# A change to a kernel

A Trainium2 kernel in raw Bass. Each change is traced through the code before it is run; then its result is given, and at the end why.

## The inputs

From the reference program:

~~~python
D_MODEL = 1024
BATCH = 1
SEQ = 256
DEPTH = 2
N_A = DEPTH // 2
N_B = DEPTH - N_A
CONV_W = 3
N_HEADS = 8
HEAD_DIM = D_MODEL // N_HEADS
BLOCK = 256
TOPK = 3
Q_CHUNK = 32
ROT_DIM = HEAD_DIM // 4
ROPE_THETA = 500000.0
MEM_LEN = 256
MEM_HEADS = 4
MEM_HEAD_DIM = D_MODEL // MEM_HEADS
D_FF = ((8 * D_MODEL + 3 * 256 - 1) // (3 * 256)) * 256
EPS = 1e-6
DEPTH_2 = 1
DN_HEADS = 8
DN_HEAD_DIM = 128
DN_WIDTH = DN_HEADS * DN_HEAD_DIM
CONV_K = 5
CHUNK = 64
MLA_HEADS = 8
Q_LORA = 512
KV_LORA = 256
NOPE_DIM = 128
ROPE_DIM = 64
V_DIM = 128
QK_DIM = NOPE_DIM + ROPE_DIM
MLA_WIDTH = MLA_HEADS * V_DIM
ROPE_THETA_2 = 10000.0
Q_BLOCK = 128
N_EXPERTS = 16
CAPACITY_FACTOR = 2
D_EXPERT = 1024
N_BRANCHES = 2
N_MOD = 6
IN_SPLITS = (3 * DN_WIDTH,
             DN_WIDTH,
             2 * DN_HEADS,
             2 * DN_HEADS,
             Q_LORA,
             KV_LORA,
             ROPE_DIM,
             N_BRANCHES * D_MODEL)
N_IN = sum(IN_SPLITS)
def setup_inputs(seed=0):
    out = dict(first_inputs(seed))
    for name, value in second_inputs(seed + 1).items():
        if name != "x":
            out[name + "_2"] = value
    return out
def setup_inputs(seed=0):
    import zlib
    import numpy as np
    out = dict(_drawn_inputs(seed))
    spreads = {}
    factors = {'norm_mem': 8.0,
     'norm_memkv': 8.0,
     'norm_ffn': 3.278,
     'norm_final': 2.714,
     'kv_norm': 8.0,
     'b_mod_2': 4.165,
     'g_mix_2': 5.612,
     'a_log_2': 2.745,
     'dn_o_gain_2': 8.0,
     'q_gain_2': 8.0,
     'w_uq_2': 3.131,
     'kv_gain_2': 8.0,
     'g_ffn_2': 5.005}
    for name, (base, spread) in spreads.items():
        noise = np.random.default_rng([zlib.crc32(name.encode()), seed]).standard_normal(out[name].shape)
        drawn = base * np.exp(spread * noise) if base else spread * noise
        out[name] = __import__('jax').numpy.asarray(drawn.astype(out[name].dtype))
    for name, factor in factors.items():
        out[name] = (out[name] * factor).astype(out[name].dtype)
    return out
~~~

## The kernel

This version passes the check below. Parts that the changes do not touch are left out, as marked.

~~~python
import math
import concourse.bass as bass
import numpy as np
from concourse import mybir
ALU = mybir.AluOpType
ACT = mybir.ActivationFunctionType
F32 = mybir.dt.float32
F32R = mybir.dt.float32r
I32 = mybir.dt.int32
AX_X = mybir.AxisListType.X
P = 128
EPS = 1e-6
RING = 4
# ... lines 14 to 16 left out
BANK = 512
SEQ = 256
D = 1024
KT = D // P
TT = SEQ // P
# ... lines 22 to 31 left out
N_EXP = 16
CAP = 2 * SEQ // N_EXP
# ... lines 34 to 38 left out
class Queue:
# ... lines 40 to 42 left out
    def do(self, fn, *after):
        self.n += 1
        def run(e):
            for sem, value in after:
                e.wait_ge(sem, value)
            fn(e).then_inc(self.sem, 1)
        self.ops.append(run)
        return (self.sem, self.n)
    def raw(self, fn):
        self.ops.append(fn)
# ... lines 53 to 59 left out
    def link_but_one(self, ins, last=False):
# ... lines 61 to 64 left out
def build(nc, A, out):
    sbuf_at = {}
    top = [0]
    def place(name, shape, dt, offset=None):
        size = 4 * int(np.prod(shape[1:]))
        if offset is None:
            offset = top[0]
            top[0] += (size + 31) // 32 * 32
        sbuf_at[name] = offset
        return nc.alloc_sbuf_tensor_at(name, list(shape), dt, offset=BASE + offset)
    BASE = (nc.sbuf_base + 63) // 64 * 64
    S = {n: nc.alloc_semaphore(n) for n in (
        "pe_done", "act_done", "dve_done", "pool_done", "sp_done",
        "pe_chain", "act_chain", "dve_chain", "pool_chain",
        "hi_ready", "lo_ready", "chunk_used", "act_evac", "dve_evac")}
    raw_in = [nc.alloc_semaphore(f"raw_in{s}") for s in range(RING)]
    pe = Queue(S["pe_done"], S["pe_chain"])
    act = Queue(S["act_done"], S["act_chain"])
# ... lines 83 to 91 stand in the diff
    side = [place(f"w_mod{s}", [P, 2, D], F32) for s in range(RING)]
    ident = place("ident", [P, P], F32)
    ones = place("ones", [P, P], F32)
    vcol = place("vcol", [P, 256], F32)
    small = place("small", [P, 192], F32)
    neg_half = place("neg_half", [P, 4], F32)
    eps = place("eps", [P, 4], F32)
    swap1 = place("swap1", [ROT, ROT], F32)
    rope1 = place("rope1", [ROT, 2, SEQ], F32)
    rope2 = place("rope2", [P, 2, SEQ], F32)
    x = place("x", [P, TT, D], F32)
    h_hi = place("h_hi", [P, KT, SEQ], F32R)
    h_lo = place("h_lo", [P, KT, SEQ], F32R)
    xn = place("xn", [P, TT, D], F32)
# ... lines 106 to 109 left out
    class Stream:
# ... lines 111 to 114 left out
        bank = 0
# ... lines 116 to 123 left out
    def finish(rows_done, rows):
        stored = nc.alloc_semaphore("stored")
        waits = [all_used(), dve_evacs(), act_evacs(), (S["pool_done"], pool.n)]
        def store(e):
            for t_ in range(TT):
                for w in rows_done[t_]:
                    e.wait_ge(*w)
                e.dma_start(out[0][t_ * P:(t_ + 1) * P, :], rows[:, t_, :]).then_inc(stored, 16)
            for w in waits:
                e.wait_ge(*w)
            e.wait_ge(stored, 16 * TT)
        sp.raw(store)
        with nc.Block() as block:
            for engine, queue in ((block.tensor, pe), (block.scalar, act), (block.vector, dve),
                                  (block.gpsimd, pool), (block.sync, sp)):
                def run(e, queue=queue):
                    for op in queue.ops:
                        op(e)
                engine(run)
# ... lines 143 to 177 left out
    def hi_split(e, m, slot):
# ... lines 179 to 183 left out
        e.activation(whi[slot][:, 0:w], raw[slot][:, 0:w], ACT.Copy).then_inc(S["hi_ready"], 1)
# ... lines 185 to 195 left out
    def gemm(n, source, pe_chunk, act_chunk=None, dve_chunk=None, ready=(), act_ready=(),
# ... lines 197 to 203 left out
        b0 = st.bank if bank0 is None else bank0
        st.bank = (b0 + n) % RING
# ... lines 206 to 235 left out
        def runner(split, chunk, waits, sem, evbase, links, chain):
            def run(e):
                def one(c, u):
                    splits(e, c, u, split)
                    if chunk is not None:
                        if isinstance(c, int) and c == 0:
                            for s_, v_ in waits:
                                e.wait_ge(s_, v_)
# ... lines 244 to 247 left out
                if chunk is not None and n >= 2 * RING:
                    for s_, v_ in waits:
                        e.wait_ge(s_, v_)
# ... lines 251 to 270 left out
        st.bank = (bk + 1) % RING
# ... lines 272 to 406 left out
    for n_, k_ in VROWS:
# ... lines 408 to 413 left out
    misc = nc.alloc_semaphore("vectors_in")
    mix_in = nc.alloc_semaphore("first_gain_in")
    x_in = nc.alloc_semaphore("x_in")
    pos_in = nc.alloc_semaphore("positions_in")
# ... lines 418 to 425 left out
    def load_vectors(e):
        for n_, k_ in VROWS[1:]:
# ... lines 428 to 434 left out
        for j, nm in enumerate(("positions", "positions_2")):
            e.dma_start(pos_i[:, j, :], A[nm].broadcast_to((P, SEQ))).then_inc(pos_in, 16)
    MISC = (misc, 16 * (len(VROWS) + 1))
    t_ones = pool.do(lambda e: e.memset(ones[:, :], 1.0))
    t_nh = pool.do(lambda e: e.memset(neg_half[:, :], -0.5))
# ... lines 440 to 453 left out
    for n_ in range(4):
        dve.raw(lambda e, n_=n_: e.memset(small[:, 164 + n_:165 + n_], 0.0).then_inc(S["chunk_used"], 1))
    act.do(lambda e: e.activation(small[:, 160:161], neg_half[:, 0:1], ACT.Square), t_nh)
    for n_ in range(4):
        dve.raw(lambda e, n_=n_: e.memset(small[:, 179 + n_:180 + n_], 0.0).then_inc(S["act_evac"], 1))
        dve.raw(lambda e, n_=n_: e.memset(small[:, 168 + n_:169 + n_], 0.0).then_inc(S["dve_evac"], 1))
        dve.raw(lambda e, n_=n_: e.memset(small[:, 172 + n_:173 + n_], 0.0).then_inc(S["lo_ready"], 1))
# ... lines 461 to 464 left out
    def rstd_rows(src, ready, width, half=None, by_act=False):
# ... lines 466 to 471 left out
        b_ = act.do(lambda e: e.activation(xn[:, 1, 0:width], src[:, 1, :], ACT.Square,
                                           accum_out=ss[:, 1:2]), *(half or ready))
# ... lines 474 to 484 left out
    def norm_rows(src, ready, half=None, by_act=False):
# ... lines 486 to 502 left out
    def split_features(toks, gain, free, into=None, behind=None):
# ... lines 504 to 545 left out
    def norm_to_features(src, ready, gain, free, vector=None):
        rows = norm_rows(src, ready)
# ... lines 548 to 551 left out
    def attention(heads, kts, scale, score, v, pbuf, ptbuf, ready, causal=None, free=(), vector=None, beside=None, behind=None, ahead=None):
# ... lines 553 to 556 left out
        def scores(h):
            b = h % 2
            w = list(ready) + ([xfree[b]] if xfree[b] else []) + ([t_soft[h - 2]] if h >= 2 else [])
            tok = None
            for t_ in range(TT):
                tok = pe.do(lambda e, h=h, t_=t_, b=b: score(e, h, t_, X[b][:, t_ * SEQ:t_ * SEQ + keys_of[t_]]), *w)
                w = []
            return tok
        def softmax(h, ts):
# ... lines 566 to 582 left out
            for t_ in range(TT):
                te = act.do(lambda e, t_=t_, n=keys_of[t_]: e.activation(
                    p3[:, t_, 0:n], src[:, t_, 0:n], ACT.Exp, bias=nb[:, t_:t_ + 1], scale=scale,
                    accum_out=den[:, t_:t_ + 1]), t, *wfree)
# ... lines 587 to 592 left out
        def turn(h, tp):
            b = h % 2
            w = [tp] + ([xfree[2]] if xfree[2] else []) + [t_id]
            for m in range(2):
                for t_ in range(first_q[m] // P, TT):
                    tok = pe.do(lambda e, m=m, t_=t_, b=b: e.transpose(
# ... lines 599 to 613 left out
        def values(h, tc):
            w = [tc] + ([xfree[3]] if xfree[3] else [])
            for d in range(kts):
                for m in range(2):
                    f0 = (h * kts + d) * P
                    tok = pe.do(lambda e, d=d, m=m, f0=f0, q=first_q[m]: e.matmul(
# ... lines 620 to 631 left out
        ts = scores(0)
        tp = softmax(0, ts)
        for h in range(heads):
            if h + 1 < heads:
                ts = scores(h + 1)
# ... lines 637 to 680 left out
    mod_used = nc.alloc_semaphore("mod_used")
    side_in = [nc.alloc_semaphore(f"mod_in{s}") for s in range(RING)]
# ... lines 683 to 685 left out
    def mod_load(v_, j):
        n_ = MOD_ORDER.index(v_)
        def load(e):
            if n_:
                e.wait_ge(mod_used, 4 * (n_ - 1) + j + 1)
            e.dma_start(side[j][:, :, :], A["w_mod_2"][0].rearrange("(k p) n -> p k n", p=P)
                        [:, 2 * j:2 * j + 2, v_ * D:(v_ + 1) * D]).then_inc(side_in[j], 16)
        return load
    def modulate(v_, j):
        n_ = MOD_ORDER.index(v_)
# ... lines 696 to 715 left out
    mem_in = nc.alloc_semaphore("mem_in")
# ... lines 717 to 719 left out
    for t_ in range(TT):
# ... lines 721 to 734 left out
    rows = norm_rows(x, [(x_in, 16)])
# ... lines 736 to 757 left out
    gemm(4, cols(W), fm_chunk(h_hi, h_lo), act_chunk=copy_bc(0), ready=[th])
# ... lines 759 to 801 left out
    for j, (tab, n_) in enumerate(((rope1, ROT), (rope2, P))):
# ... lines 803 to 805 left out
    def mem_attention(l, features, into, key, vector):
        W = A["mem_w_kv"][l]
        x_ready = dve_evacs()
        rows = norm_rows(x, [x_ready])
# ... lines 810 to 830 left out
    def ffn(l, prepare=None, between=None, after_bank=None):
# ... lines 832 to 849 left out
        gemm(FT, source, fm_chunk(h_hi, h_lo), act_chunk=act_silu, dve_chunk=dve_gate, dve_links=2,
             ready=[tx], act_ready=[tx], dve_ready=[tx], beside={5: load_late} if l else None)
# ... lines 852 to 857 left out
        for b in DOWN_BANKS:
            t_, hf = b // 2, b % 2
            xs = x[:, t_, hf * BANK:(hf + 1) * BANK]
            tok = dve.do(lambda e, b=b, xs=xs: e.tensor_tensor(xs, xs, G[b][:, :], ALU.add), done[b])
# ... lines 862 to 864 left out
            if b == 3:
                half = [tok]
        return tok, half, extra
    DOWN_BANKS = (2, 3, 0, 1)
    down_bank = nc.alloc_semaphore("down_bank")
# ... lines 870 to 918 left out
    def rope_fm(buf, tiles, tab, swap, rows, ready, tmp, first=0, between=None):
# ... lines 920 to 941 left out
    rows = norm_rows(x, [tx], tx1)
# ... lines 943 to 956 left out
    rows = norm_rows(mem, [(mem_in, 16), t1])
# ... lines 958 to 991 left out
    gt = place("gt", [P, 2, D], F32, offset=F0)
# ... lines 993 to 999 left out
    gt_in, gfin_in = nc.alloc_semaphore("gt_in"), nc.alloc_semaphore("gfin_in")
    columns_in = nc.alloc_semaphore("feature_columns_in")
    def load_late(e):
        for w in mem_done:
            e.wait_ge(*w)
        for j, v_ in enumerate((2, 5)):
            e.dma_start(gtb[:, j, :], A["b_mod_2"][:, v_ * D:(v_ + 1) * D].broadcast_to((P, D))).then_inc(gt_in, 16)
        for dst, v_ in ((bpair[:, 0:8], A["b_mod_2"][:, 3 * D:4 * D]), (bpair[:, 8:16], A["b_mod_2"][:, 4 * D:5 * D]), (xgain, A["g_ffn_2"])):
            e.dma_start(dst, v_.rearrange("a (p k) -> (a p) k", k=KT)).then_inc(columns_in, 16)
        e.dma_start(gfin[:, :], A["norm_final"].rearrange("(a d) -> a d", a=1).broadcast_to((P, D))).then_inc(gfin_in, 16)
        for j, nm in enumerate(("a_log_2", "dt_bias_2")):
            e.dma_start(dtb[:, j, :], A[nm].rearrange("a b c -> a (b c)").broadcast_to((P, 16))).then_inc(gfin_in, 16)
    def modulation_prepare():
        after = [all_used(), dve_evacs()]
# ... lines 1014 to 1019 left out
        for j, v_ in enumerate((2, 5)):
# ... lines 1021 to 1028 left out
        for j, (v_, gain) in enumerate(((0, None), (1, "g_mix_2"), (3, None), (4, "g_ffn_2"))):
# ... lines 1030 to 1053 left out
    sums = small[:, 96:104]
# ... lines 1055 to 1089 left out
    for hf in range(2):
# ... lines 1091 to 1098 left out
    for t_ in range(TT):
# ... lines 1100 to 1156 left out
    conv_silu = nc.alloc_semaphore("conv_silu")
# ... lines 1158 to 1234 left out
        cs = slice(64 * b, 64 * b + 64)
# ... lines 1236 to 1259 left out
    for t_ in range(TT):
        tp = pe.do(lambda e, t_=t_: e.transpose(X[2][:, t_ * 96:t_ * 96 + 96], krab[:, t_ * P:(t_ + 1) * P], ident[0:96, 0:96]),
                   t_krab, xfree[2])
# ... lines 1263 to 1275 left out
    def gained_latents(j, k0, k1):
        for k in range(k0, k1):
            g_ = col("q_gain_2", k) if j == 0 else col("kv_gain_2", k - 4)
# ... lines 1279 to 1294 left out
    for t_ in range(TT):
        tp = pe.do(lambda e, t_=t_: e.transpose(X[3][:, t_ * P:(t_ + 1) * P], krT[:, t_, :, :].rearrange("p a n -> p (a n)"), ident[:, :]),
                   t_krT, xfree[3])
# ... lines 1298 to 1318 left out
    rotated_in = [nc.alloc_semaphore(f"rotated_in{c}") for c in range(4)]
# ... lines 1320 to 1366 left out
    tp = pe.do(lambda e: e.matmul(X[2][:, 0:SEQ], swap2[:, :], krr[:, :], start=True, stop=True), t_krr, t_swap2, xfree[2])
# ... lines 1368 to 1370 left out
        cs = slice(64 * b, 64 * b + 64)
        dve.do(lambda e, b=b, cs=cs: e.tensor_tensor(krz[b][cs, :], krr[cs, :], krt[cs, :], ALU.add), t, t_l)
# ... lines 1373 to 1391 left out
    for b in range(2):
        cs = slice(64 * b, 64 * b + 64)
        pool.do(lambda e, b=b, cs=cs: e.memset(blk[cs, cs], 1.0), t)
        pool.do(lambda e, b=b, cs=cs: e.memset(hal[cs, b, :], 1.0), t)
        t2 = pool.do(lambda e, b=b, cs=cs: e.memset(tri[cs, :, cs], 1.0), t)
        pool.do(lambda e, cs=cs: e.affine_select(out=id64[cs, :], in_=id64[cs, :], compare_op=ALU.not_equal,
                                                 fill=1.0, base=0, pattern=[[-1, CH]], channel_multiplier=1), t2)
        pool.do(lambda e, cs=cs: e.affine_select(out=tri[cs, 0, cs], in_=tri[cs, 0, cs], compare_op=ALU.is_ge,
                                                 fill=0.0, base=0, pattern=[[1, CH]], channel_multiplier=-1), t2)
        pool.do(lambda e, cs=cs: e.affine_select(out=tri[cs, 1, cs], in_=tri[cs, 1, cs], compare_op=ALU.is_ge,
                                                 fill=0.0, base=0, pattern=[[-1, CH]], channel_multiplier=1), t2)
# ... lines 1403 to 1407 left out
        for d_ in range(2):
            v_ = msk[cs, 0, d_, :].rearrange("p (n s) -> p n s", s=2)
# ... lines 1410 to 1413 left out
        for l in range(6):
            sz = 2 ** (l + 1)
            v_ = lev[cs, l, :].rearrange("p (n s) -> p n s", s=sz)
# ... lines 1417 to 1432 left out
    def gates():
# ... lines 1434 to 1436 left out
        t1 = dve.do(lambda e: e.tensor_tensor(s2, s2, s1, ALU.min), t1)
# ... lines 1438 to 1445 left out
        t1 = dve.do(lambda e: e.scalar_tensor_tensor(out=s1, in0=s1, scalar=0.0, in1=s2, op0=ALU.max, op1=ALU.add), t1, t)
        t1 = dve.do(lambda e: e.scalar_tensor_tensor(out=gg, in0=s1, scalar=-1.0, in1=dtb[:, 0:1, :].broadcast_to((P, TT, 16)),
# ... lines 1448 to 1451 left out
        for t_ in range(TT):
# ... lines 1453 to 1470 left out
        for kind, g_ in enumerate((be, eg)):
# ... lines 1472 to 1485 left out
    class Group:
# ... lines 1487 to 1519 left out
        def decays(self, bk, bfree, *free):
# ... lines 1521 to 1530 left out
            def spread(n_, buf):
                for t_ in range(TT):
                    R[(n_, t_)] = pe.do(lambda e, t_=t_, buf=buf: e.matmul(
                        bk[t_][:, :], blk[:, :], buf[:, t_, :, :].rearrange("p s j -> p (s j)"), start=True, stop=True),
                        diag[(n_, t_)], *bfree[t_])
# ... lines 1536 to 1567 left out
        def masks(self, bk, bfree, *free):
# ... lines 1569 to 1571 left out
            for n_, other in enumerate((kf, qf)):
                w = [self.t_unit, *bfree[n_]]
                for t_ in range(TT):
                    for h in range(4):
                        for b in range(2):
                            cs = slice(t_ * P + 64 * b, t_ * P + 64 * b + 64)
                            o_ = t_ * 256 + h * 64
# ... lines 1579 to 1605 left out
        def inverse(self, bk, bfree, turn_bank, hooks, scaled_free, *free):
# ... lines 1607 to 1618 left out
            def small_mm(out_bank, lhs, rhs, *w):
                for s_ in range(NS):
                    for b in range(2):
                        cs = slice(64 * b, 64 * b + 64)
                        tok = pe.do(lambda e, cs=cs, s_=s_: e.matmul(out_bank[cs, s_ * 64:s_ * 64 + 64], lhs[cs, s_, :],
# ... lines 1624 to 1650 left out
            def scaled_keys(turned, t_):
                from_, store, b, tp = turned[t_]
                for d_ in range(2):
                    for h in range(4):
                        s_ = d_ * 8 + self.h0 + h
                        tok = act.do(lambda e, d_=d_, h=h, s_=s_: e.activation(
# ... lines 1657 to 1660 left out
            def scaled_keys_dve(turned, t_):
                from_, store, b, tp = turned[t_]
                for d_ in range(2):
                    gv = streams(ek, self.h0)[:, t_, d_, :].rearrange("p (h a) -> p h a", a=1).broadcast_to((P, 4, P))
                    tok = dve.do(lambda e, d_=d_, gv=gv: e.tensor_tensor(
# ... lines 1666 to 1669 left out
            def scaled_values(turned, t_):
                from_, store, b, tp = turned[t_]
                for c in (2 * t_, 2 * t_ + 1):
                    cs = slice(64 * (c % 2), 64 * (c % 2) + 64)
                    for d_ in range(2):
                        step = 3 - c if d_ else c
                        gv = streams(beta, self.h0)[cs, t_, d_, :].rearrange("p (h a) -> p h a", a=1).broadcast_to((64, 4, P))
                        tok = dve.do(lambda e, cs=cs, step=step, gv=gv: e.tensor_tensor(
# ... lines 1678 to 1707 left out
        def recur(self, bk, bfree, *free):
# ... lines 1709 to 1716 left out
            for step in range(4):
                way = [(d_, *place_of(d_, step)) for d_ in range(2)]
                dst = early[:, step, :, :] if step < 2 else o_late[step - 2][:, :, :]
                if step:
# ... lines 1721 to 1732 left out
                    if step < 3:
                        for d_, t_, b, cs, tok_ in way:
                            for h in range(4):
                                g_ = t_ * 16 + d_ * 8 + h0 + h
# ... lines 1737 to 1893 left out
        st.bank = (b + 1) % RING
# ... lines 1895 to 1920 left out
        for n_ in range(3):
# ... lines 1922 to 2046 left out
    def dn_part(e, dst, slot, ks, ts=range(TT)):
# ... lines 2048 to 2080 left out
    def dn_chunk(c, ts=range(TT)):
        return lambda e, c_, u, slot: dn_part(e, G[u], slot, range(4, 8) if c < 2 else range(8), ts)
    def merge(c):
        def chunk(e, c_, u, ch):
            if c:
                e.wait_ge(S["dve_evac"], ev_m + c)
            cs = slice(c * 256, (c + 1) * 256)
# ... lines 2088 to 2090 left out
    def turn_columns(src, c, bk, *w):
        for kk in range(2):
            for t_ in range(TT):
                tp = pe.do(lambda e, kk=kk, t_=t_: e.transpose(
                    bk[:, kk * SEQ + t_ * P:kk * SEQ + (t_ + 1) * P],
                    src[:, t_, (2 * c + kk) * P:(2 * c + kk + 1) * P], ident[:, :]), *w)
# ... lines 2097 to 2099 left out
    def merged_features(c, t_in):
        tp = turn_columns(merged, c, X[c], t_in, xfree[c])
        x3 = X[c][:, :].rearrange("p (k t) -> p k t", k=2)
        dsl = slice(2 * c, 2 * c + 2)
        th = act.do(lambda e: e.activation(h_hi[:, dsl, :], x3, ACT.Copy), tp)
        tl = dve.do(lambda e: e.tensor_tensor(h_lo[:, dsl, :], x3, h_hi[:, dsl, :].bitcast(F32), ALU.subtract), th)
# ... lines 2106 to 2110 left out
    rw_in = nc.alloc_semaphore("router_in")
    cE, m8, sm, iot = small[:, 64:80], small[0:N_EXP, 80:88], small[:, 88:96].rearrange("p (a t) -> p a t", a=4), small[:, 96:128]
    by_k = lambda v_: mcol[:, v_, :].rearrange("p (k a) -> p k a", a=1).broadcast_to((P, KT, N_EXP))
    zr = place("zr", [N_EXP, SEQ], F32, offset=sbuf_at["rope2"])
# ... lines 2115 to 2123 left out
        tp = pe.do(lambda e: e.matmul(X[3][:, 0:N_EXP], ones[:, :], aff[:, 0, 0, :], start=True, stop=True), t_b, xfree[3])
# ... lines 2125 to 2127 left out
    gemm(1, cols(A["w_o_dn_2"][0]), dn_chunk(0), dve_chunk=merge(0), dve_links=1, dve_ready=[t_gates_z, onorm[1].ts[1]])
    t_merge[0] = dve_evacs()
    for c in range(1, 4):
        half = chunk_in_parts(cols(A["w_o_dn_2"][0], first=c * 256),
                              [lambda e, u, slot, c=c, t=t: dn_chunk(c, (t,))(e, 0, u, slot) for t in range(TT)],
                              dve_chunk=merge(c), dve_links=1, by_dve=True, split_at=0 if c < 3 else None)
        next(half)
# ... lines 2135 to 2139 left out
        for _ in half:
# ... lines 2141 to 2144 left out
    E, C = N_EXP, CAP
    NSLOT, NCH, SINGLE = 22, 12 * E, 36
    first = st.n + 4
    ring_at = [sbuf_at[f"{n_}{(first + i) % RING}"] for i in range(RING) for n_ in ("w_raw", "w_hi")]
    free_in_order = (F0 + 24576, F0 + 32768, A0 + 16384, A0 + 24576, A0 + 32768, S0, S0 + 24576,
                     S0 + 8192, S0 + 16384, A0, A0 + 8192, *ring_at, A0 + 40960, XN, sbuf_at["x"])
    R0, H0 = sbuf_at["w_raw0"], sbuf_at["w_hi0"]
    four_of = lambda a_: [a_ + 8192 * i for i in range(4)]
    place_at = [*four_of(S0), *four_of(A0), *(free_in_order[i] for i in (0, 1, 4, 19, 20, 21)), *four_of(R0), *four_of(H0)]
    wexp = [place(f"w_exp{n_}", [P, 2, D], F32, offset=at) for n_, at in enumerate(place_at)]
    wfour = [place(f"w_exp_four{m}", [P, KT, D], F32, offset=at) for m, at in enumerate((R0, H0, S0, A0))]
    four_in = [nc.alloc_semaphore(f"expert_four_in{m}") for m in range(4)]
    e_in = [nc.alloc_semaphore(f"expert_in{s_}") for s_ in range(NSLOT)]
    def order():
        for x_ in range(E):
# ... lines 2160 to 2169 left out
        name, x_, j = list(order())[n_]
# ... lines 2171 to 2196 left out
        for n_ in range(3):
# ... lines 2198 to 2209 left out
    mk_ = place("mk_", [E, SEQ], F32, offset=sbuf_at["rope2"] + 1024)
    act.do(lambda e: e.activation(small[:, 177:178], neg_half[:, 0:1], ACT.Exp))
    def residual(c):
        def chunk(e, c_, u, ch):
            if c:
                e.wait_ge(S["dve_evac"], ev_r + c)
            cs = slice(c * 256, (c + 1) * 256)
            ch.link(e.tensor_tensor(mt[:, c % 2, :, :], G[u][:, :].rearrange("p (t n) -> p t n", t=TT),
                                    gt[:, 0:1, cs].broadcast_to((P, TT, 256)), ALU.mult))
# ... lines 2219 to 2221 left out
    ssq = small[:, 128:136].rearrange("p (t c) -> p t c", t=TT)
    t_sq, t_xr, t_log = [], {}, None
    def row_squares(c, t_in):
        for t_ in range(TT):
            cs = slice(c * 256, (c + 1) * 256)
            if c < 3:
                t_sq.append(act.do(lambda e, t_=t_: e.activation(jx[:, t_, cs], x[:, t_, cs], ACT.Square,
                                                                 accum_out=ssq[:, t_, c:c + 1]), t_in, t_merged))
            else:
                t_sq.append(dve.do(lambda e, t_=t_: e.tensor_tensor_reduce(
                    out=jx[:, t_, cs], in0=x[:, t_, cs], in1=x[:, t_, cs], scale=1.0, scalar=0.0,
                    op0=ALU.mult, op1=ALU.add, accum_out=ssq[:, t_, c:c + 1]), t_in, t_merged))
    def raw_features(c, t_in):
        b = c % 2
        tp = turn_columns(x, c, X[b], t_in, xfree[b])
        t_xr[c] = xfree[b] = act.do(lambda e: e.activation(
            xr[:, 2 * c:2 * c + 2, :], X[b][:, :].rearrange("p (k t) -> p k t", k=2), ACT.Copy), tp, t_merged)
    warm = place("warm", [P, 384], F32R, offset=F0 + 41024)
    t_warm = act.do(lambda e: e.activation(warm[:, :].rearrange("p (a j) -> p a j", a=3),
                                           ident[:, :].rearrange("p (a j) -> p a j", a=1).broadcast_to((P, 3, P)), ACT.Copy), *t_o)
    def unread(e, bk, n, of=None):
        of = warm[:, :] if of is None else of
        for _ in range(n):
            e.matmul(bk[:, 0:384], of[:, 0:P], of, start=True, stop=True)
    def unread_in_X(n):
        waits = [t_warm, xfree[3]]
        def run(e):
            for w in waits:
# ... lines 2250 to 2259 stand in the diff
            for k in (2 * c, 2 * c + 1):
                tok = pe.do(lambda e, t_=t_, k=k: e.matmul(
                    X[2 + t_][:, 0:E], xr[:, k, t_ * P:(t_ + 1) * P], rwg[:, k, :],
                    start=(k == 0), stop=(k == KT - 1)), t_xr[c], t_rw, xfree[2 + t_])
        return tok
    def out_part(ks):
        def part(e, u, slot):
            for t in range(TT):
                xs, dst = slice(t * P, (t + 1) * P), G[u][:, t * 256:(t + 1) * 256]
                for k in ks:
# ... lines 2270 to 2272 left out
                    e.matmul(dst, h_hi[:, k, xs], w0, start=(k == 0 and t == 0), stop=False)
                    e.matmul(dst, h_hi[:, k, xs], w1, start=False, stop=False)
                    ins = e.matmul(dst, h_lo[:, k, xs], w0, start=False, stop=(k == KT - 1 and t == TT - 1))
# ... lines 2276 to 2285 left out
    for c in range(1, 4):
        gemm(1, cols(A["w_out_2"][0], first=c * 256), tm_chunk(h_hi, h_lo), dve_chunk=residual(c), dve_links=1,
# ... lines 2288 to 2293 left out
    t_x1 = dve_evacs()
    row_squares(3, t_x1)
    raw_features(3, t_x1)
    router_part(2)
    t_log = router_part(3)
    residual_in(0)
    rs, rq = small[:, 136:138], small[:, 138:140]
    t = dve.do(lambda e: e.tensor_reduce(rq, ssq, AX_X, ALU.add), *t_sq)
# ... lines 2302 to 2312 stand in the diff
    cap_free = [all_used(), t_x1]
    x_hi, x_lo = (buf[:, :, :].rearrange("p k t -> p (k t)").rearrange("p (t d) -> p t d", t=TT) for buf in (h_hi, h_lo))
    eights_of = lambda v_: v_.rearrange("p (h q) -> p h q", h=KT)
    by_eights = lambda v_: v_.rearrange("p (q h) -> p h q", h=KT)
    def rows_hi(t_):
        act.do(lambda e: e.activation(eights_of(x_hi[:, t_, :]), by_eights(x[:, t_, :]), ACT.Copy, scale=rs[:, t_:t_ + 1]), t_rs, all_used())
    def rows_lo(t_):
        tn = act.do(lambda e: e.activation(eights_of(xn[:, t_, :]), by_eights(x[:, t_, :]), ACT.Copy, scale=rs[:, t_:t_ + 1]), t_rs)
        x_read[t_] = tn
        return pool.do(lambda e: e.tensor_tensor(x_lo[:, t_, :], xn[:, t_, :], x_hi[:, t_, :].bitcast(F32), ALU.subtract), tn)
# ... lines 2323 to 2325 left out
    col3 = lambda v_: v_.rearrange("p (t a) -> p t a", a=1).broadcast_to((P, TT, E))
    a0, a1 = aff[:, 0, :, :], aff[:, 1, :, :]
    for t_ in range(TT):
# ... lines 2329 to 2340 left out
    for t_ in range(TT):
        tp = pe.do(lambda e, t_=t_: e.transpose(X[1][0:E, t_ * P:(t_ + 1) * P], a0[:, t_, :], ident[:, :]), t_aff, xfree[1])
    t_held = residual_in(1)
# ... lines 2344 to 2346 left out
    for r_ in range(C // 8):
# ... lines 2348 to 2352 left out
    for t_ in range(TT):
        tp = pe.do(lambda e, t_=t_: e.transpose(X[1][:, t_ * E:(t_ + 1) * E], mk_[:, t_ * P:(t_ + 1) * P], ident[0:E, 0:E]),
                   t_mk, xfree[1])
    t_mkT = xfree[1] = act.do(lambda e: e.activation(mkT, X[1][:, 0:TT * E].rearrange("p (t n) -> p t n", t=TT), ACT.Copy), tp)
    t = dve.do(lambda e: e.tensor_tensor_scan(ps, mk_[:, :], zr[:, :], 0.0, ALU.add, ALU.add), t_mk, t_z0r)
    for t_ in range(TT):
        tp = pe.do(lambda e, t_=t_: e.transpose(X[0][:, t_ * E:(t_ + 1) * E], ps[:, t_ * P:(t_ + 1) * P], ident[0:E, 0:E]), t, xfree[0])
    unread_in_X(4)
    t = dve.do(lambda e: e.tensor_tensor(a1, X[0][:, 0:TT * E].rearrange("p (t n) -> p t n", t=TT), mkT, ALU.mult), tp, t_mkT)
    xfree[0] = t
    H = E // 2
    half = lambda buf, t_, hf: buf[:, t_, hf * H * C:(hf + 1) * H * C].rearrange("p (e c) -> p e c", e=H)
    by_half = lambda v_, t_, hf: v_[:, t_, hf * H:(hf + 1) * H].rearrange("p (e a) -> p e a", a=1).broadcast_to((P, H, C))
    t_S = {}
    for hf in range(2):
        for t_ in range(TT):
# ... lines 2369 to 2377 stand in the diff
    def expert_chunk(e, name, x_, j, dst, lhs):
        n_ = chunk_at[name, x_, j]
        e.wait_ge(*landed(n_))
        for kk in range(2):
            for c in range(4):
                ins = e.matmul(dst[32 * c:32 * c + 32, :], lhs(2 * j + kk),
                               half_of(n_)[:, kk, c * W4:(c + 1) * W4],
                               start=(j == 0 and kk == 0), stop=(j == 3 and kk == 1))
        ins.then_inc(e_used, 1)
    xe_at = {}
    def first_gate(j, gathered):
        def run(e):
            e.wait_ge(*gathered)
            expert_chunk(e, "w_gate_2", 0, j, XG[0][:, 0:W4], lambda k: xeT[:, k, 0:C])
        pe.raw(run)
    for n_, (hf, k) in enumerate((hf, k) for hf in range(2) for k in range(KT)):
        b = 1 + n_ % 3
        cs = slice(hf * H * C, (hf + 1) * H * C)
        for i, (t_, part) in enumerate((t_, part) for t_ in range(TT) for part in (x_hi, x_lo)):
            tp = pe.do(lambda e, b=b, k=k, t_=t_, part=part, i=i, cs=cs: e.matmul(
                X[b][:, 0:H * C], part[:, t_, k * P:(k + 1) * P], Sa[:, t_, cs],
                start=(i == 0), stop=(i == 3)), t_S[hf, t_], t_rows[t_], xfree[b])
        xe_at[k] = act.do(lambda e, b=b, k=k, cs=cs: e.activation(xeT[:, k, cs], X[b][:, 0:H * C], ACT.Identity,
                                                                  bias=xbias[:, k:k + 1], scale=xgain[:, k:k + 1]), tp, *cap_free)
        xfree[b] = xe_at[k]
        if n_ in (2, 4, 6, 8):
            first_gate(n_ // 2 - 1, xe_at[min(n_ - 1, KT - 1)])
    e4 = lambda buf, t_: buf[:, t_, :].rearrange("p (e c) -> p e c", e=E)
# ... lines 2406 to 2411 stand in the diff
        return (e_used, chunk_at[name, x_, j] + 1)
    def sp_experts(e):
        for i in range(7, NSLOT):
            if i == 7:
                e.wait_ge(*t_merged)
            elif 11 <= i < 19:
                e.wait_ge(S["chunk_used"], RING + first - 4 + (i - 11) // 2 + 1)
            elif i == 19:
                e.wait_ge(*t_x1)
            elif i == 20:
                e.wait_ge(*t_rows[1])
            elif i == 21:
# ... lines 2424 to 2426 left out
        for n_ in range(NSLOT, SINGLE):
            e.wait_ge(e_used, n_ - NSLOT + 1)
            load_chunk(e, n_)
        for m in range(SINGLE // 4, NCH // 4 - 1):
            e.wait_ge(e_used, 4 * (m - 4) + (4 if m >= SINGLE // 4 + 4 else -2))
            load_four(e, m)
        for n_ in range(NCH - 4, NCH):
            load_chunk(e, n_)
    sp.raw(sp_experts)
    def pe_experts(e):
        def gate_up(x_):
            if x_ >= 2:
                e.wait_ge(e_hid, x_ - 1)
            for name, o_ in (("w_gate_2", 0), ("w_up_2", W4)):
                for j in range(4):
                    if x_ == 0 and o_ == 0:
                        continue
                    expert_chunk(e, name, x_, j, XG[x_ % 2][:, o_:o_ + W4], lambda k: xeT[:, k, x_ * C:(x_ + 1) * C])
                    if x_ == E - 1:
                        e.wait_ge(e_hid, x_)
# ... lines 2447 to 2492 stand in the diff
    g2_in = nc.alloc_semaphore("g_final_in")
    def act_experts(e):
        for w in done_before:
            e.wait_ge(*w)
        def silu(x_):
            e.wait_ge(*used("w_up_2", x_, 3))
# ... lines 2499 to 2513 stand in the diff
            e.wait_ge(*w)
        def hidden(x_):
            e.wait_ge(e_silu, x_ + 1)
            if x_ >= 2:
                e.wait_ge(e_hT, x_ - 1)
            e.tensor_tensor(hx[x_ % 2][:, :], sg[x_ % 2][:, :], XG[x_ % 2][:, W4:2 * W4], ALU.mult).then_inc(e_hid, 1)
            e.wait_ge(e_hid, x_ + 1)
            if x_ >= 2:
                e.wait_ge(*used("w_down_2", x_ - 2, 3))
            e.transpose(hT[x_ % 2][:, :, :], hx[x_ % 2][:, :].rearrange("p (q h) -> p h q", h=KT)).then_inc(e_hT, 1)
# ... lines 2524 to 2565 stand in the diff
    f2 = np.float32(THETA_2) ** (-np.arange(ROPE_2 // 2, dtype=np.float32) / np.float32(ROPE_2 // 2))
    inv[:, 0] = np.tile(f1, 8)
    inv[:, 1] = np.tile(f2, 4)
    return {"inv_freq": inv}
def kernel(**inputs):
    import concourse.bacc as bacc
    from concourse.bass_utils import run_bass_kernel_spmd
    nc = bacc.Bacc("TRN2", target_bir_lowering=False, num_devices=1, dynamic_dma_scratch_size=1024)
    arrays, A = {}, {}
    for name, value in list(inputs.items()) + list(constants().items()):
        a = np.ascontiguousarray(value)
        arrays[f"in_{name}_dram"] = a
        A[name] = nc.dram_tensor(f"in_{name}_dram", a.shape, mybir.dt.from_np(a.dtype), kind="ExternalInput").ap()
# ... lines 2579 to 2582 left out
~~~

## The check

Each version is built for the chip and then run in the instruction-level simulator with its race detector on. The run must end, and the outputs must be finite and agree with the reference within bounds. A version can fail by a data race, a semaphore race, a deadlock, NaN or inf, wrong values, a read of memory that it has not written, or a refusal by the build. The simulator fills memory that was never written with NaN and refuses most reads of bytes that still belong to an earlier tile. The race detector takes semaphore waits and drains, with what follows from them, as order. Queue order serves between TensorE's matmuls and transposes, except in the row-tile case below; on another engine it does not order a compute instruction's write after an earlier compute instruction's read, whatever the distance. It also counts as data races, when nothing orders them, two engines on one PSUM bank and 32-partition quadrant, reads included; two matmuls from different row tiles of one tiling mode into one bank and quadrant; and two Pool instructions in which different Q7 cores both read or both write the same 16 partitions, the cores being counted from each operand's start partition. A wait on an engine's compute instruction covers its earlier compute instructions. Most reads of SBUF or PSUM bytes last written under another tensor's name are refused, padding included.

## Change 1, to the kernel above

~~~diff
--- before.py
+++ after.py
@@ -83,9 +83,9 @@
     dve = Queue(S["dve_done"], S["dve_chain"])
     pool = Queue(S["pool_done"], S["pool_chain"])
     sp = Queue(S["sp_done"], None)
-    bank = [nc.alloc_psum_tensor(f"bank{b}", [P, BANK], F32) for b in range(8)]
-    G = bank[:4]
-    X = bank[4:]
+    sums_at = nc.alloc_psum_tensor("bank_sums", [P, 4 * BANK], F32)
+    G = [sums_at[:, b * BANK:(b + 1) * BANK] for b in range(4)]
+    X = [nc.alloc_psum_tensor(f"bank{b}", [P, BANK], F32) for b in range(4)]
     raw = [place(f"w_raw{s}", [P, CHUNK_W], F32) for s in range(RING)]
     whi = [place(f"w_hi{s}", [P, CHUNK_W], F32R) for s in range(RING)]
     wlo = [place(f"w_lo{s}", [P, CHUNK_W], F32R, offset=sbuf_at[f"w_raw{s}"]) for s in range(RING)]
@@ -2250,10 +2250,10 @@
                 e.wait_ge(*w)
             unread(e, X[3], n)
         pe.raw(run)
-    def residual_in(t_):
-        for hf in range(2):
-            tok = pe.do(lambda e, hf=hf: e.matmul(G[2 * t_ + hf][:, :], ident[:, :], x[:, t_, hf * BANK:(hf + 1) * BANK],
-                                                  start=True, stop=False), t_x1)
+    def residual_in(half):
+        for c in (2 * half, 2 * half + 1):
+            tok = pe.do(lambda e, c=c: e.matmul(G[c][:, :].rearrange("p (t n) -> p t n", t=TT), ident[:, :],
+                                                x[:, :, c * 256:(c + 1) * 256], start=True, stop=False), t_x1)
         return tok
     def router_part(c):
         for t_ in range(TT):
@@ -2302,11 +2302,13 @@
     t = dve.do(lambda e: e.tensor_scalar(rq, rq, 1.0 / D, EPS, ALU.mult, ALU.add), t)
     t_rs = pool.do(lambda e: e.tensor_tensor(rs, rq, neg_half[:, 0:2], ALU.pow), t, t_nh, pool_last())
     xeT = place("xeT", [P, KT, E * C], F32, offset=F0 + 8192)
-    ye = place("ye", [P, 2, D], F32, offset=sbuf_at["h_hi"])
     Sa = place("Sa", [P, TT, E * C], F32R, offset=sbuf_at["rope1"])
     SG = place("SG", [P, TT, E * C], F32, offset=sbuf_at["h_hi"])
     mkT = rwg[:, 0:TT, :]
-    GT = place("GT", [P, E // 4, SEQ], F32, offset=sbuf_at["h_lo"])
+    sgr = [place(f"sgr{j}", [P, TT, 4, C], F32, offset=sbuf_at["h_hi"] + 4096 + 1024 * j) for j in range(2)]
+    gtq = place("gtq", [P, D // 4], F32, offset=sbuf_at["h_hi"] + 6144)
+    GT = [place(f"GT{j}", [P, SEQ], F32, offset=sbuf_at["h_lo"] + 1024 * j) for j in range(2)]
+    yx = [place(f"yx{j}", [P, D // 4], F32, offset=sbuf_at["h_lo"] + 2048 + 1024 * j) for j in range(2)]
     sg = [place(f"sg{j}", [P, KT * C], F32, offset=sbuf_at["h_lo"] + 4096 + 1024 * j) for j in range(2)]
     hx = [place(f"hx{j}", [P, KT * C], F32, offset=sbuf_at["h_lo"] + 6144 + 1024 * j) for j in range(2)]
     hT = [place(f"hT{j}", [P, KT, C], F32, offset=F0 + 41024 + 1024 * j) for j in range(2)]
@@ -2369,9 +2371,9 @@
             t_S[hf, t_] = dve.do(lambda e, t_=t_, hf=hf: e.tensor_tensor(
                 half(Sa, t_, hf), iot.rearrange("p (a c) -> p a c", a=1).broadcast_to((P, H, C)),
                 by_half(a1, t_, hf), ALU.is_equal), t, t_i)
-    e_used, e_silu, e_hid, e_hT, e_yev, e_gates, e_out = (nc.alloc_semaphore(n_) for n_ in (
+    e_used, e_silu, e_hid, e_hT, e_yev, e_spread, e_turned, e_gates, e_out = (nc.alloc_semaphore(n_) for n_ in (
         "expert_chunk_used", "expert_silu", "expert_hidden", "expert_hidden_T",
-        "expert_y_dve", "gates_turned", "expert_group_out"))
+        "expert_y_dve", "gates_spread", "gates_turned", "gates_copied", "expert_out"))
     XG, XD, XT = X[0:2], X[2], X[3]
     chunk_at = {key: n_ for n_, key in enumerate(order())}
     W4 = D // 4
@@ -2406,6 +2408,8 @@
     for t_ in range(TT):
         t_SG = dve.do(lambda e, t_=t_: e.tensor_tensor(
             e4(SG, t_), e4(Sa, t_).bitcast(F32), a0[:, t_, :].rearrange("p (e a) -> p e a", a=1).broadcast_to((P, E, C)), ALU.mult), tp)
+    for c in range(4):
+        dve.do(lambda e, c=c: e.tensor_copy(gtq[32 * c:32 * c + 32, :], gt[32 * c:32 * c + 32, 1, c * 256:(c + 1) * 256]), tp)
     done_before = [(S["pe_done"], pe.n), (S["act_done"], act.n), (S["dve_done"], dve.n), act_evacs(), dve_evacs()]
     act.do(lambda e: e.activation(small[:, 178:179], neg_half[:, 0:1], ACT.Silu))
     def used(name, x_, j):
@@ -2447,46 +2451,46 @@
                         unread(e, XG[E % 2], 4, Sa[:, 0, 0:384])
         def down(x_):
             e.wait_ge(e_hT, x_ + 1)
-            if x_ == E - 1:
-                into = XG[E % 2]
-            elif x_:
+            if x_:
                 e.wait_ge(e_yev, x_)
-                into = XD
-            else:
-                e.wait_ge(e_gates, 2)
-                into = XD
+            into = XG[E % 2] if x_ == E - 1 else XD
             for j in range(4):
                 expert_chunk(e, "w_down_2", x_, j, into[:, 0:W4], lambda k: hT[x_ % 2][:, k, :])
-                if x_ == E - 2:
-                    unread(e, XG[E % 2], 4, Sa[:, 0, 0:384])
-                elif x_ == E - 1:
-                    unread(e, XT, (2, 4, 2, 6)[j], Sa[:, 0, 0:384])
-        def turn_gates():
-            e.wait_ge(*t_SG)
-            e.wait_ge(*xe_at[KT - 1])
-            for g_ in range(E // 4):
-                for t_ in range(TT):
-                    o_ = (g_ % 2) * SEQ + t_ * P
-                    ins = e.transpose((XD, XT)[g_ // 2][:, o_:o_ + P], SG[:, t_, g_ * P:(g_ + 1) * P], ident[:, :])
-            ins.then_inc(e_gates, 1)
-        def group_out(g_):
-            for hf in range(2):
-                e.wait_ge(e_yev, 4 * g_ + 4 + (hf if g_ == E // 4 - 1 else 0))
-                for t_ in range(TT):
-                    e.matmul(G[2 * t_ + hf][:, :], GT[:, g_, t_ * P:(t_ + 1) * P], ye[:, g_ % 2, hf * BANK:(hf + 1) * BANK],
-                             start=False, stop=(g_ == E // 4 - 1)).then_inc(e_out, 1)
+                if x_ == E - 1:
+                    if j == 1:
+                        expert_out(E - 2)
+                    if j < 3:
+                        unread(e, XG[1 - E % 2], (2, 3, 3)[j], Sa[:, 0, 0:384])
+        def turn_gates(x_):
+            if x_ == 0:
+                e.wait_ge(*xe_at[KT - 1])
+            else:
+                e.wait_ge(e_gates, x_ - 1)
+            e.wait_ge(e_spread, x_ + 1)
+            for t_ in range(TT):
+                o_ = (x_ % 2) * SEQ + t_ * P
+                ins = e.transpose(XT[:, o_:o_ + P], sgr[x_ % 2][:, t_, :, :].rearrange("p a c -> p (a c)"), ident[:, :])
+            ins.then_inc(e_turned, 1)
+        def expert_out(x_):
+            e.wait_ge(e_gates, x_ + 1)
+            e.wait_ge(e_yev, x_ + 1)
+            for t_ in range(TT):
+                for c in range(4):
+                    cs = slice(32 * c, 32 * c + 32)
+                    ins = e.matmul(G[c][:, t_ * 256:(t_ + 1) * 256], GT[x_ % 2][cs, t_ * P:(t_ + 1) * P], yx[x_ % 2][cs, :],
+                                   start=False, stop=(x_ == E - 1 and t_ == TT - 1))
+            ins.then_inc(e_out, 1)
         for x_ in range(E):
             gate_up(x_)
-            if x_ == 0:
-                turn_gates()
-            else:
+            turn_gates(x_)
+            if x_:
                 down(x_ - 1)
             if x_ == E - 1:
                 unread(e, XG[E % 2], 4, Sa[:, 0, 0:384])
-            if x_ % 4 == 1 and x_ > 4:
-                group_out(x_ // 4 - 1)
+            if x_ > 1:
+                expert_out(x_ - 2)
         down(E - 1)
-        group_out(E // 4 - 1)
+        expert_out(E - 1)
     pe.raw(pe_experts)
     gf2 = place("gf2b", [P, D], F32, offset=F0 + 16384)
     rows = place("rows", [P, TT, D], F32, offset=F0 + 8192)
@@ -2499,15 +2503,22 @@
             if x_ >= 2:
                 e.wait_ge(e_hid, x_ - 1)
             e.activation(sg[x_ % 2][:, :], XG[x_ % 2][:, 0:W4], ACT.Silu).then_inc(e_silu, 1)
+        def spread(x_):
+            if x_ >= 2:
+                e.wait_ge(e_turned, x_ - 1)
+            e.activation(sgr[x_ % 2][:, :, :, :], SG[:, :, x_ * C:(x_ + 1) * C].rearrange("p t (a c) -> p t a c", a=1).broadcast_to((P, TT, 4, C)),
+                         ACT.Copy).then_inc(e_spread, 1)
+        def gates_copied(x_):
+            e.wait_ge(e_turned, x_ + 1)
+            if x_ >= 2:
+                e.wait_ge(e_out, x_ - 1)
+            e.activation(GT[x_ % 2][:, :], XT[:, (x_ % 2) * SEQ:(x_ % 2 + 1) * SEQ], ACT.Copy).then_inc(e_gates, 1)
         for x_ in range(E):
+            spread(x_)
             silu(x_)
             if x_ == E - 1:
                 e.dma_start(gf2[:, :], A["g_final_2"].rearrange("(a d) -> a d", a=1).broadcast_to((P, D))).then_inc(g2_in, 16)
-            if x_ == 0:
-                e.wait_ge(e_gates, 1)
-                for b in range(2):
-                    ins = e.activation(GT[:, 2 * b:2 * b + 2, :], (XD, XT)[b][:, :].rearrange("p (g t) -> p g t", g=2), ACT.Copy)
-                ins.then_inc(e_gates, 1)
+            gates_copied(x_)
     act.raw(act_experts)
     def dve_experts(e):
         for w in done_before:
@@ -2524,42 +2535,45 @@
         def y(x_):
             e.wait_ge(*used("w_down_2", x_, 3))
             from_ = XG[E % 2] if x_ == E - 1 else XD
-            if x_ >= 8 and x_ % 4 == 0:
-                e.wait_ge(e_out, 4 * (x_ // 4 - 1))
-            for c in range(4):
-                ins = e.tensor_tensor(ye[32 * (x_ % 4):32 * (x_ % 4) + 32, x_ // 4 % 2, c * W4:(c + 1) * W4],
-                                      from_[32 * c:32 * c + 32, 0:W4], gt[32 * c:32 * c + 32, 1, c * W4:(c + 1) * W4], ALU.mult)
-                if c == 3 or (c == 1 and x_ == E - 1):
-                    ins.then_inc(e_yev, 1)
+            if x_ >= 2:
+                e.wait_ge(e_out, x_ - 1)
+            e.tensor_tensor(yx[x_ % 2][:, :], from_[:, 0:W4], gtq[:, :], ALU.mult).then_inc(e_yev, 1)
         for x_ in range(E):
             hidden(x_)
             if x_:
                 y(x_ - 1)
         y(E - 1)
     dve.raw(dve_experts)
-    outs = E // 4 * 4
-    msq, rstd = small[:, 128:132], small[:, 136:138]
-    inv_rms, gained_rows, squared = {}, {}, {}
-    for n_, (hf, t_) in enumerate((hf, t_) for hf in range(2) for t_ in range(TT)):
-        cs = slice(hf * BANK, (hf + 1) * BANK)
-        summed = (e_out, outs - 4 + n_ + 1)
-        squared[t_] = act.do(lambda e, t_=t_, hf=hf, cs=cs: e.activation(
-            xn[:, t_, cs], G[2 * t_ + hf][:, :], ACT.Square, scale=D ** -0.5, accum_out=msq[:, 2 * t_ + hf:2 * t_ + hf + 1]), summed)
-        if hf:
-            t = dve.do(lambda e, t_=t_: e.scalar_tensor_tensor(
-                out=rstd[:, t_:t_ + 1], in0=msq[:, 2 * t_:2 * t_ + 1], scalar=EPS, in1=msq[:, 2 * t_ + 1:2 * t_ + 2],
-                op0=ALU.add, op1=ALU.add), squared[t_])
-            inv_rms[t_] = pool.do(lambda e, t_=t_: e.tensor_tensor(rstd[:, t_:t_ + 1], rstd[:, t_:t_ + 1], neg_half[:, 0:1], ALU.pow), t, t_nh)
-        if n_ < 3:
-            gained_rows[t_, hf] = dve.do(lambda e, t_=t_, hf=hf, cs=cs: e.tensor_tensor(
-                rows[:, t_, cs], G[2 * t_ + hf][:, :], gf2[:, cs], ALU.mult), squared[t_], (g2_in, 16))
-    c1 = slice(BANK, 2 * BANK)
-    rows_done = [[act.do(lambda e, t_=t_: e.activation(rows[:, t_, 0:BANK], rows[:, t_, 0:BANK], ACT.Copy, scale=rstd[:, t_:t_ + 1]),
-                         inv_rms[t_], gained_rows[t_, 0])] for t_ in range(TT)]
-    rows_done[0].append(dve.do(lambda e: e.tensor_scalar(rows[:, 0, c1], rows[:, 0, c1], rstd[:, 0:1], None, ALU.mult), inv_rms[0], gained_rows[0, 1]))
-    rows_done[1].append(dve.do(lambda e: e.scalar_tensor_tensor(out=rows[:, 1, c1], in0=G[3][:, :], scalar=rstd[:, 1:2], in1=gf2[:, c1],
-                                                                op0=ALU.mult, op1=ALU.mult), inv_rms[1], (g2_in, 16)))
-    return finish(rows_done, rows)
+    def final_rows():
+        sums = lambda t_, b: sums_at[:, b * BANK:(b + 2) * BANK].rearrange("p (c t n) -> p t c n", c=2, t=TT)[:, t_, :, :]
+        side = lambda v_, b: v_[:, b * 256:(b + 2) * 256].rearrange("p (c n) -> p c n", c=2)
+        msq, rstd = small[:, 128:132], small[:, 136:138]
+        summed = (e_out, E)
+        half = slice(BANK, 2 * BANK)
+        def squared(t_, b, *ts):
+            return act.do(lambda e: e.activation(side(xn[:, t_, :], b), sums(t_, b), ACT.Square, scale=D ** -0.5,
+                                                 accum_out=msq[:, 2 * t_ + b // 2:2 * t_ + b // 2 + 1]), *ts)
+        def inverse_rms(t_, *ts):
+            t = dve.do(lambda e: e.scalar_tensor_tensor(out=rstd[:, t_:t_ + 1], in0=msq[:, 2 * t_:2 * t_ + 1], scalar=EPS,
+                                                        in1=msq[:, 2 * t_ + 1:2 * t_ + 2], op0=ALU.add, op1=ALU.add), *ts)
+            return pool.do(lambda e: e.tensor_tensor(rstd[:, t_:t_ + 1], rstd[:, t_:t_ + 1], neg_half[:, 0:1], ALU.pow), t, t_nh)
+        sq_00, sq_10 = squared(0, 0, summed), squared(1, 0, summed)
+        copied = dve.do(lambda e: e.tensor_copy(side(xn[:, 0, :], 2), sums(0, 2)), summed)
+        sq_01 = dve.do(lambda e: e.tensor_tensor_reduce(
+            out=rows[:, 0, half], in0=xn[:, 0, half], in1=xn[:, 0, half], scale=1.0 / D, scalar=0.0,
+            op0=ALU.mult, op1=ALU.add, accum_out=msq[:, 1:2]), copied)
+        inv_0 = inverse_rms(0, sq_00, sq_01)
+        sq_11 = squared(1, 2, copied)
+        gained_01 = dve.do(lambda e: e.tensor_tensor(rows[:, 0, half], xn[:, 0, half], gf2[:, half], ALU.mult), sq_01, (g2_in, 16))
+        gained_00 = dve.do(lambda e: e.tensor_tensor(side(rows[:, 0, :], 0), sums(0, 0), side(gf2[:, :], 0), ALU.mult), sq_10)
+        inv_1 = inverse_rms(1, sq_10, sq_11)
+        gained_11 = dve.do(lambda e: e.tensor_tensor(side(rows[:, 1, :], 2), sums(1, 2), side(gf2[:, :], 2), ALU.mult), sq_11)
+        return [
+            [act.do(lambda e: e.activation(rows[:, 0, :], rows[:, 0, :], ACT.Copy, scale=rstd[:, 0:1]), inv_0, gained_00)],
+            [act.do(lambda e: e.activation(rows[:, 1, half], rows[:, 1, half], ACT.Copy, scale=rstd[:, 1:2]), inv_1, gained_11),
+             dve.do(lambda e: e.scalar_tensor_tensor(out=side(rows[:, 1, :], 0), in0=sums(1, 0), scalar=rstd[:, 1:2], in1=side(gf2[:, :], 0),
+                                                     op0=ALU.mult, op1=ALU.mult), inv_1)]]
+    return finish(final_rows(), rows)
 def constants():
     inv = np.zeros((P, 2), np.float32)
     f1 = np.float32(THETA_1) ** (-np.arange(0, ROT, 2, dtype=np.float32) / np.float32(ROT))
~~~

### Trace

1. Hunks in order.
 - PSUM: one tensor `bank_sums` of four banks with `G` as slices of it, and `X` as four tensors.
 - `residual_in(half)`: bank c now holds columns 256c..256c+255 of both token tiles.
 - New SBUF: `sgr`, `gtq`, per-expert `GT`, `yx`; `ye` is gone.
 - Semaphores: `e_spread`, `e_turned`; `e_gates` and `e_out` change meaning.
 - DVE: four copies into `gtq`.
 - PE: `down`, `turn_gates(x_)`, `expert_out(x_)`.
 - ACT: `spread`, `gates_copied`. DVE: `y`.
 - Tail: `final_rows`.

2. PSUM size and names. `bank_sums` is 4*512*4 = 8192 bytes, `X` another 8192, so 16 KiB exactly. `G[b]` starts at a multiple of 2048 bytes, one bank each. Writers and readers of G share one tensor name.

3. `residual_in`. The output `G[c]` viewed as t n has 2*256 = 512 columns; `x[:, :, c*256:(c+1)*256]` matches. Call 0 opens banks 0 and 1 and call 1 opens 2 and 3, as before, behind `t_x1`. Both calls read both halves of x; `t_held` is the last matmul and matmuls complete in order, so it covers them all. The wait for slot 21, which lands on x, is left out.

4. SBUF overlays.
 - h_hi (8192 bytes): `SG` 0..4096, `sgr` 4096..6144 (2*4*32*4 = 1024 each), `gtq` 6144..7168.
 - h_lo: `GT` 0..2048, `yx` 2048..4096, then `sg` and `hx` up to 8192.
 Nothing live overlaps. Do the gather matmuls still read `x_hi` when `gtq` is written? The copies wait on `tp`, the last gather matmul. `sgr` and `GT` come after `done_before`, which holds `(S["pe_done"], pe.n)`; `yx` follows the same waits on DVE.

5. Semaphore list: nine variables and nine strings, all distinct. `done_before` is taken after the `gtq` copies, so `y` sees them complete.

6. Layout. `spread` broadcasts SG's [P,TT,32] to [P,TT,4,32]. Its transpose puts at row 32c+s the gate of slot s, for each c. `yx` row 32c+s holds down output columns 256c.. for slot s, times `gtq` from `gt[..., 1, c*256...]`. The product over rows 32c..32c+31 goes to `G[c][:, t_*256...]`, matching the residual. `y` has one PSUM input, which VectorE allows.

7. Row tiles. `expert_out` runs K=32 matmuls from row tiles 0, 32, 64, 96. Do two of them write one bank? Tile c writes only `G[c]`, for both t_ and all experts, so among these matmuls no bank sees two row tiles. Does the single increment on the last matmul cover the others? The Trainium skill's TensorE page says concurrent matmuls complete in program order, so it does.

8. Accumulation. `residual_in` has `start=True` over the whole bank, and each later matmul has `start=False`, so it adds. The PSUM page ties clearing to the first-matmul flag; no other start reaches these banks. The final stop is at t_=1 only; the page gives the last flag no effect.

9. XT bank: `turn_gates(x_)` waits only `e_gates >= x_-1`. For x_=1 that is 0. Can `gates_copied(0)` still be reading half 0 while PE writes half 1 of the same bank? It would be a conflict. But the transposes also wait `e_spread >= 2`; `spread(1)` stands behind `gates_copied(0)` on ACT, and a wait on ACT's compute instruction covers its earlier compute instructions. At x_=7, `e_spread >= 8` covers `gates_copied(6)`; at 15, `e_spread >= 16` covers `gates_copied(14)`. The suspicion fails.

10. The removed wait `e_gates >= 2` before `down(0)`: XD = X[2] was last read by the `xeT` activation of n_=13. PE waited `xe_at[KT-1]` (n_=15) in `turn_gates(0)`, ahead of `down(0)`. The removed `t_SG` wait is replaced by `e_spread >= 1`, itself behind DVE's `done_before`.

11. Reuse of double buffers.
 - `spread(2)` waits `e_turned >= 1`.
 - `gates_copied(2)` and `y(2)` wait `e_out >= 1`, raised by `expert_out(0)`.
 - At 15 the values are 14, 14, 14.
 - PE's `expert_out(x)` waits x+1 on both `e_gates` and `e_yev`.
 Each buffer's read precedes its rewrite.

12. Deadlock, trip 0: spread(0), turn(0), copy(0), silu(0), hidden(0) need nothing later. Trip 2: PE gate_up(2) needs `e_hid >= 1`; turn(2) needs spread(2), behind copy(1), which has no `e_out` wait; down(1) needs `e_yev >= 1`, where y(0) needs down(0) from trip 1; expert_out(0) follows, and copy(2) waits for it, but PE needs copy(2) at the earliest, through spread(3), at trip 3. Trip 7: copy(7) waits `e_out >= 6`, expert_out(5), at the end of PE trip 7. Both move on.

13. End: expert_out(13) in trip 15 makes `e_out` 14. `down(15)` needs y(14), whose wait is 13. After j=1, expert_out(14) needs `e_yev >= 15`, already reached, and copy(14), before spread(15). y(15) needs 14; expert_out(15) needs 16 and 16. `e_out` ends at 16 = `summed`. The `unread` calls in `down(15)` write XG[1], whose readers silu(15) and hidden(15) ended before `e_hT` = 16.

14. Tail banks. ACT sq_00 and sq_10 read banks 0,1; DVE `copied` reads 2,3. sq_11 reads 2,3 after `copied`; gained_00 reads 0,1 after sq_10; gained_11 reads 2,3 after sq_11; the last DVE op reads 0,1 after inv_1. No two engines meet in a bank. The Trainium skill's advanced page permits one instruction to read several banks.

15. Tail data. `msq` columns 0,1,2,3 come from sq_00, sq_01, sq_10, sq_11; Square with D^-0.5 equals scale 1/D. `copied` writes `xn[:, 0, half]` before sq_01 reads it under that name; ACT's scratch goes to other parts of xn. sq_01's scratch in rows is overwritten by gained_01 behind its token. The gf2 readers follow DVE's wait on `(g2_in, 16)`. The ACT scaling of row 0 waits on gained_00, which covers gained_01. `side` and `half` are local to `final_rows`, so the earlier closures keep their objects.

16. The riskiest new access is the transpose into one half of XT beside ACT's copy of the other; `e.wait_ge(e_spread, x_ + 1)` closes it. Nothing traced fails, so the forecast is a pass, with remaining doubt in the left-out lines.

Verdict before the run: it passes the check (chance of passing: 88 in 100).

### Result

The version passed the check. It also gave the right result on a Trainium2 chip.

## Why change 1 passed

A near version failed with a data race:

~~~text
PsumBankConflict: PSUM bank conflict (core 0): DVE READ(bank_sums) and the earlier Activation READ(bank_sums) both use PSUM bank 0, partitions 0-31, and nothing orders them: the earlier instruction is Activation instruction #778 and engine DVE is only synchronized with Activation instructions through #776.
Prior Instruction I-15036 : ACT Activation wait:S[expert_out]>=16 out=[dt.float32@xn_77_set+1024:[[2048, 128], [1, 1024]], dt.float32@small_68_set+129:[[192, 128], [1, 1]]] in=[dt.float32@bank_sums_set+256:[[2048, 128], [512, 4], [1, 256]], 0, 0.03125, 0] func=ActivationFunctionType.Square  update:S[act_done]++1
[cut]
~~~

From that version to this one:

~~~diff
--- before.py
+++ after.py
@@ -2545,19 +2545,34 @@
         y(E - 1)
     dve.raw(dve_experts)
-    quarters = lambda v_: v_.rearrange("p (c n) -> p c n", c=4)
-    sums_of = lambda t_: sums_at[:, :].rearrange("p (c t n) -> p t c n", c=4, t=TT)[:, t_, :, :]
-    msq, rstd = small[:, 128:130], small[:, 136:138]
-    rows_done = []
-    for t_ in range(TT):
+    def final_rows():
+        sums = lambda t_, b: sums_at[:, b * BANK:(b + 2) * BANK].rearrange("p (c t n) -> p t c n", c=2, t=TT)[:, t_, :, :]
+        side = lambda v_, b: v_[:, b * 256:(b + 2) * 256].rearrange("p (c n) -> p c n", c=2)
+        msq, rstd = small[:, 128:132], small[:, 136:138]
         summed = (e_out, E)
-        t = act.do(lambda e, t_=t_: e.activation(quarters(xn[:, t_, :]), sums_of(t_), ACT.Square, scale=D ** -0.5,
-                                                 accum_out=msq[:, t_:t_ + 1]), summed)
-        gained_rows = dve.do(lambda e, t_=t_: e.tensor_tensor(quarters(rows[:, t_, :]), sums_of(t_), quarters(gf2[:, :]), ALU.mult),
-                             summed, (g2_in, 16))
-        t = dve.do(lambda e, t_=t_: e.tensor_scalar(rstd[:, t_:t_ + 1], msq[:, t_:t_ + 1], EPS, None, ALU.add), t)
-        t = pool.do(lambda e, t_=t_: e.tensor_tensor(rstd[:, t_:t_ + 1], rstd[:, t_:t_ + 1], neg_half[:, 0:1], ALU.pow), t, t_nh)
-        rows_done.append([dve.do(lambda e, t_=t_: e.tensor_scalar(rows[:, t_, :], rows[:, t_, :], rstd[:, t_:t_ + 1], None, ALU.mult),
-                                 t, gained_rows)])
-    return finish(rows_done, rows)
+        half = slice(BANK, 2 * BANK)
+        def squared(t_, b, *ts):
+            return act.do(lambda e: e.activation(side(xn[:, t_, :], b), sums(t_, b), ACT.Square, scale=D ** -0.5,
+                                                 accum_out=msq[:, 2 * t_ + b // 2:2 * t_ + b // 2 + 1]), *ts)
+        def inverse_rms(t_, *ts):
+            t = dve.do(lambda e: e.scalar_tensor_tensor(out=rstd[:, t_:t_ + 1], in0=msq[:, 2 * t_:2 * t_ + 1], scalar=EPS,
+                                                        in1=msq[:, 2 * t_ + 1:2 * t_ + 2], op0=ALU.add, op1=ALU.add), *ts)
+            return pool.do(lambda e: e.tensor_tensor(rstd[:, t_:t_ + 1], rstd[:, t_:t_ + 1], neg_half[:, 0:1], ALU.pow), t, t_nh)
+        sq_00, sq_10 = squared(0, 0, summed), squared(1, 0, summed)
+        copied = dve.do(lambda e: e.tensor_copy(side(xn[:, 0, :], 2), sums(0, 2)), summed)
+        sq_01 = dve.do(lambda e: e.tensor_tensor_reduce(
+            out=rows[:, 0, half], in0=xn[:, 0, half], in1=xn[:, 0, half], scale=1.0 / D, scalar=0.0,
+            op0=ALU.mult, op1=ALU.add, accum_out=msq[:, 1:2]), copied)
+        inv_0 = inverse_rms(0, sq_00, sq_01)
+        sq_11 = squared(1, 2, copied)
+        gained_01 = dve.do(lambda e: e.tensor_tensor(rows[:, 0, half], xn[:, 0, half], gf2[:, half], ALU.mult), sq_01, (g2_in, 16))
+        gained_00 = dve.do(lambda e: e.tensor_tensor(side(rows[:, 0, :], 0), sums(0, 0), side(gf2[:, :], 0), ALU.mult), sq_10)
+        inv_1 = inverse_rms(1, sq_10, sq_11)
+        gained_11 = dve.do(lambda e: e.tensor_tensor(side(rows[:, 1, :], 2), sums(1, 2), side(gf2[:, :], 2), ALU.mult), sq_11)
+        return [
+            [act.do(lambda e: e.activation(rows[:, 0, :], rows[:, 0, :], ACT.Copy, scale=rstd[:, 0:1]), inv_0, gained_00)],
+            [act.do(lambda e: e.activation(rows[:, 1, half], rows[:, 1, half], ACT.Copy, scale=rstd[:, 1:2]), inv_1, gained_11),
+             dve.do(lambda e: e.scalar_tensor_tensor(out=side(rows[:, 1, :], 0), in0=sums(1, 0), scalar=rstd[:, 1:2], in1=side(gf2[:, :], 0),
+                                                     op0=ALU.mult, op1=ALU.mult), inv_1)]]
+    return finish(final_rows(), rows)
 def constants():
     inv = np.zeros((P, 2), np.float32)
~~~

The change puts column chunk c of both token tiles into bank c, so one token tile's sums now span all four banks, two token tiles share each bank, and any two engines that work on different token tiles can meet in one bank. The tail was the easiest place to break.

The near version shows it. Its ACT `Square` read `sums_of(t_)` over all four banks (the message's input is `bank_sums_set+256` with `[512, 4], [1, 256]`, token tile 1), while the DVE `gained_rows` multiply waited only on `summed` and `(g2_in, 16)`. DVE was synchronized with ACT through #776, not #778, so both could read bank 0, partitions 0-31. The DVE side is likely a `gained_rows` multiply; the message does not name its instruction.

`final_rows` works on bank pairs. ACT takes banks 0 and 1 in `sq_00, sq_10 = squared(0, 0, summed), squared(1, 0, summed)` while DVE's `copied` takes 2 and 3. They swap only behind tokens: `sq_11 = squared(1, 2, copied)`, `gained_00` on `sq_10`, `gained_11` on `sq_11`. The last DVE read of banks 0 and 1 follows `inv_1`, which follows `sq_10`.

The rule, in the message and the Trainium skill's PSUM page: two engines may not access one bank and quadrant at once, reads included.

The trace in hindsight. Step 14 decided it: it pairs every tail read of `bank_sums` with the token that separates ACT from DVE, and the near version fails exactly there. Step 7 closed the row-tile risk with one bank per row tile, and step 9 closed the XT bank with `e_spread`.

Step 16 names the XT transpose as the riskiest access; the near version's failure lay in the tail, which step 14 covers. Steps 3 and 16 lean on left-out lines: the load for slot 21 and the rest of the unseen code. The pass settles both for the simulator, and the chip run gave the right result.

To carry over. When a change lays several tiles' sums side by side in each PSUM bank, list every later read by bank and engine, and check that a token separates any two engines in one bank and quadrant, even when both only read.
